# A change to a kernel

A Trainium2 kernel in raw Bass. Each change is traced through the code before it is run; then its result is given, and at the end why.

## The inputs

From the reference program:

~~~python
D_MODEL = 1024
BATCH = 1
SEQ = 256
DEPTH = 2
N_A_LAYERS = DEPTH // 2
N_B_LAYERS = DEPTH - N_A_LAYERS
POOL_WINDOWS = (2, 4, 8, 16)
N_POOL_GROUPS = len(POOL_WINDOWS)
POOL_GROUP = D_MODEL // N_POOL_GROUPS
HEAD_DIM = 64
N_HEADS = D_MODEL // HEAD_DIM
MOBA_BLOCK = 256
MOBA_TOPK = 3
Q_BLOCK = 128
NUM_BUCKETS = 32
MAX_DISTANCE = 128
D_FF = -(-8 * D_MODEL // (3 * 256)) * 256
EPS = 1e-6
DEPTH_2 = 1
CTX_LEN = 256
GRID_W = 64
HG_HEADS = 4
HG_DK = 128
HG_DV = 128
HG_KEY_WIDTH = HG_HEADS * HG_DK
HG_WIDTH = HG_HEADS * HG_DV
HG_CHUNK = 16
CM_CHUNK = 128
CM_GROUPS = 4
CM_WIDTH = 512
CM_GROUP_DIM = CM_WIDTH // CM_GROUPS
ROWS_PER_CHUNK = CM_CHUNK // GRID_W
SPLIT_IDX = (HG_KEY_WIDTH, 2 * HG_KEY_WIDTH, 3 * HG_KEY_WIDTH, 3 * HG_KEY_WIDTH + HG_WIDTH,
             3 * HG_KEY_WIDTH + 2 * HG_WIDTH, 3 * HG_KEY_WIDTH + 2 * HG_WIDTH + 2 * CM_WIDTH)
D_IN = 3 * HG_KEY_WIDTH + 2 * HG_WIDTH + 2 * CM_WIDTH + 2 * D_MODEL
N_EXPERTS = 64
TOP_K = 8
def setup_inputs(seed=0):
    out = dict(first_inputs(seed))
    for name, value in second_inputs(seed + 1).items():
        if name != "x":
            out[name + "_2"] = value
    return out
def setup_inputs(seed=0):
    import zlib
    import numpy as np
    out = dict(_drawn_inputs(seed))
    spreads = {}
    factors = {'ctx_2': 4.952,
     'c_ctx_2': 5.013,
     'g_post_ffn_2': 4.032,
     'lb_logits_2': 6.733,
     'g_hgrn_out_2': 2.775,
     'cm_ln_b_2': 5.651}
    for name, (base, spread) in spreads.items():
        noise = np.random.default_rng([zlib.crc32(name.encode()), seed]).standard_normal(out[name].shape)
        drawn = base * np.exp(spread * noise) if base else spread * noise
        out[name] = jnp.asarray(drawn.astype(out[name].dtype))
    for name, factor in factors.items():
        out[name] = (out[name] * factor).astype(out[name].dtype)
    return out
~~~

## The kernel

This version passes the check below. Parts that the changes do not touch are left out, as marked.

~~~python
import math
from contextlib import ExitStack, contextmanager
import numpy as np
import concourse.bass as bass
from concourse import mybir
P = 128
T = 256
NT = T // P
D = 1024
KD = D // P
D_FF = 2816
HID = 256
# ... lines 13 to 16 left out
HEADS = 16
# ... lines 18 to 31 left out
FEAT = {}
# ... lines 33 to 35 left out
    FEAT[_name] = (_at, _at + _n)
# ... lines 37 to 94 left out
    def add(self, name, k=1):
        self.n[name] = self.n.get(name, 0) + k
# ... lines 97 to 107 left out
def program(nc, stream, x, ctx, feat, rows, consts, pool_c, causal_c, buckets_c, rel_bias, w_router, w_spatial, out):
# ... lines 109 to 112 left out
    with es:
# ... lines 114 to 134 left out
        pool_m, pool_s, oneh, rb, rv, _ = place(
# ... lines 136 to 141 left out
        h2_hi, h2_lo, _ = place(att_end, ("h2_hi", [P, KD, T], f32r), ("h2_lo", [P, KD, T], f32r))
        ada_out, end = place(att_end, ("ada_out", [4, 6 * D]))
        bias, _ = place(size - 4 * HEADS * T, ("bias", [P, HEADS, T]))
        assert end <= size - 4 * HEADS * T
        fin_g, _ = place(unit_end, ("fin_g", [P, D]))
        tail = (size - 4 * (2 * 512 + 2 * D + NT * MOE_UNITS) - 64) // 32 * 32
        s0, gt1, gt2, comb, _ = place(
# ... lines 149 to 158 left out
        zf_c, _ = place(o_dir_at, ("zf_c", [P, 2, NT, 512]))
        zv_c, _ = place(ki_at, ("zv_c", [P, NT, 512]))
# ... lines 161 to 163 left out
        sgl, u_tok, vl, ga, gb, g_hi, g_lo, ln_g, ln_b, wst, sq, st8, st8b, mean, end = place(
# ... lines 165 to 169 left out
        (wr, wr_hi, wr_lo, br, sc, sel, best, gsc, gm8, gkeep, gkeep2, t64, wsum, _) = place(
            unit_end, ("wr", [P, KD, EXPERTS]), ("wr_hi", [P, KD, EXPERTS], f32r), ("wr_lo", [P, KD, EXPERTS], f32r),
            ("br", [P, EXPERTS]), ("sc", [P, NT, EXPERTS]), ("sel", [P, NT, EXPERTS]), ("best", [P, NT, 8, 8]),
            ("gsc", [P, NT, 8]), ("gm8", [P, NT, 8]), ("gkeep", [P, NT, 8]), ("gkeep2", [P, NT, 8]),
            ("t64", [P, NT, EXPERTS]), ("wsum", [P, NT]))
        ps = es.enter_context(nc.psum_tensor("ps", [P, 8, 512], f32))
# ... lines 176 to 195 left out
        hi_ready, lo_ready, piece_used = sem("hi_ready"), sem("lo_ready"), sem("piece_used")
        g_free = sem("g_free")
        x_ready, rms_ready, xn_ready = sem("x_ready"), sem("rms_ready"), sem("xn_ready")
        t_done, h_hi, h_lo = sem("t_done"), sem("h_hi"), sem("h_lo")
        silu_ready, act_ready, act_t, act_hi = sem("silu_ready"), sem("act_ready"), sem("act_t"), sem("act_hi")
        dve_step, act_step = sem("dve_step"), sem("act_step")
# ... lines 202 to 217 left out
        (sc_e, sc_t, sc_x, sc_m, sc_at, sc_ats, sc_r, sc_kh, sc_kk, sc_u, sc_o, sc_end, sc_flip, sc_sum) = (
            sem(n) for n in ("sc_e", "sc_t", "sc_x", "sc_m", "sc_at", "sc_ats", "sc_r", "sc_kh", "sc_kk", "sc_u",
                             "sc_o", "sc_end", "sc_flip", "sc_sum"))
        silu_g, gelu_r, gate_r = sem("silu_g"), sem("gelu_r"), sem("gate_r")
        (m_ms, m_rms, m_a, m_at, m_ahi, m_alo, m_v, m_z, m_b, m_bt, m_bhi, m_blo) = (
            sem(n) for n in ("m_ms", "m_rms", "m_a", "m_at", "m_ahi", "m_alo", "m_v", "m_z", "m_b", "m_bt", "m_bhi",
# ... lines 224 to 237 left out
        def _(sp):
# ... lines 239 to 245 left out
            sp.dma_start(ft[:, :], feat).then_inc(in_first, 16)
# ... lines 247 to 261 left out
        def _(pool):
# ... lines 263 to 288 left out
            nc.gpsimd.tensor_tensor(lbr[:, :, 0, :], lbr[:, :, 0, :], lbr[:, :, 1, :], ALU.subtract).then_inc(lb_diff, 1)
            pool.wait_ge(gate_ready, 1)
            for g, dst in enumerate((gt1, gt2)):
                nc.gpsimd.tensor_tensor(dst[:, :], dst[:, :], gate_rows[:, g, :], ALU.add).then_inc(pool_step, 1)
                pool.wait_ge(pool_step, g + 1)
                nc.gpsimd.tensor_tensor(dst[:, :], dst[:, :], gate_rows[:, 2 + g, :], ALU.mult).then_inc(gates_done, 1)
            pool.wait_ge(cx_ready, 2)
            nc.gpsimd.memset(ats[:, :, :], 0.0).then_inc(ats_zero, 1)
            pool.wait_ge(sc_sum, 2)
            row(ln_g[:, :], "ln_g").then_inc(in_merge, 16)
            row(ln_b[:, :], "ln_b").then_inc(in_merge, 16)
            pool.dma_start(wst[:, :, :].rearrange("p g q -> p (g q)"), w_spatial).then_inc(in_merge, 16)
# ... lines 301 to 304 left out
        def _(pe):
# ... lines 306 to 313 left out
            def done(last):
                last.then_inc(piece_used, 1)
# ... lines 316 to 318 left out
            def tok(k, t):
                return (slice(None), k, slice(t * P, (t + 1) * P))
            def free_fill():
                if pos.i is not None or pos.n.get("fill", 0) >= 2:
                    pe.wait_ge(g_free, pos("fill", -1))
            def chunk(hi, lo, kts=tuple(range(KD)), banks=None, waits=True):
                if banks is None:
                    free_fill()
                    b = pos.n.get("fill", 0) % 2
                    banks = (2 * b, 2 * b + 1)
                    pos.add("fill")
                for j in range(len(kts) // 2):
                    slot = piece()
                    for jj in range(2):
                        k = kts[2 * j + jj]
                        if waits:
                            wait_h(k)
                        for t in range(NT):
                            c = slice(jj * 512, (jj + 1) * 512)
                            last = three(ps[:, banks[t], :], hi[tok(k, t)], lo[tok(k, t)], w_hi[:, slot, c],
                                         w_lo[:, slot, c], k == kts[0], k == kts[-1])
                    done(last)
            def chunk_t(hi, lo):
                free_fill()
                b = pos.n["fill"] % 2
                pos.add("fill")
                for j in range(KD // 2):
                    slot = piece()
                    for jj in range(2):
                        k = 2 * j + jj
                        wait_h(k)
                        for m in range(4):
                            c = slice(jj * 512 + m * P, jj * 512 + (m + 1) * P)
                            o = ps[:, 2 * b + m // 2, (m % 2) * T:(m % 2 + 1) * T]
                            start = k == 0 and m % 2 == 0
                            pe.matmul(o, w_hi[:, slot, c], hi[:, k, :], start=start, stop=False, skip_group_check=True)
                            pe.matmul(o, w_lo[:, slot, c], hi[:, k, :], start=False, stop=False, skip_group_check=True)
# ... lines 356 to 372 stand in the diff
                b = pos.n["fill"] % 2
                slot = piece()
                for jj in range(2):
                    k = 2 * j + jj
                    for t in range(NT):
                        c = slice(jj * 512, (jj + 1) * 512)
                        last = three(ps[:, 2 * b + t, :], x_hi[tok(k, t)], x_lo[tok(k, t)], w_hi[:, slot, c],
                                     w_lo[:, slot, c], k == 0, k == KD - 1)
                done(last)
                if j == 3:
                    pos.add("fill")
            def unit_t(b):
                pe.wait_ge(act_ready, pos("act", 2))
                pos.add("act", 2)
                for j in range(2):
                    for t in range(NT):
                        last = pe.transpose(ps[:, 2 * b, j * T + t * P:j * T + (t + 1) * P],
                                            a_tok[:, t, j * P:(j + 1) * P], ident)
                last.then_inc(act_t, 1)
            def down(fills, stop=False):
                for j in range(2):
                    slot = piece()
                    pe.wait_ge(g_free, pos("fill", -fills))
                    for t in range(NT):
                        for h in range(2):
                            c = slice(h * 512, (h + 1) * 512)
# ... lines 399 to 401 left out
            def unit_step():
                for j in range(3):
                    gu(j)
                unit_t((pos.n["fill"] - 1) % 2)
                gu(3)
                down(1)
            def units(loops, peeled):
# ... lines 409 to 412 left out
                for b in range(4):
                    pe.matmul(ps[:, 4 + b, :], zero[:, :], x_hi[:, 0:2, :].rearrange("p k t -> p (k t)"),
                              start=True, stop=False, skip_group_check=True)
                for _ in range(peeled):
                    unit_step()
                with pos.loop(pe, loops, UNITS_PER | {"h": 0, "xn": 0}):
                    for _ in range(2):
                        unit_step()
                unit_t((pos.n["fill"] - 1) % 2)
# ... lines 422 to 424 left out
            pm0 = pool_m[:, 0:4 * T].rearrange("p (w t) -> p w t", w=4)
            pm1 = pool_m[:, 4 * T:].rearrange("p (w t) -> p w t", w=4)
            pe.wait_ge(xn_ready, 2)
            for j in range(4):
                for kk in range(2):
                    k = 2 * j + kk
                    o = ps[:, 4 + j, kk * T:(kk + 1) * T]
                    pe.matmul(o, xn[:, 0, k * P:(k + 1) * P], pm0[:, j, :], start=True, stop=False)
# ... lines 433 to 436 left out
            for j in range(2):
                slot = piece()
                for g in range(2):
                    grp = 2 * j + g
                    for kk in range(2):
                        wait_h(2 * grp + kk)
# ... lines 443 to 465 left out
            pe.wait_ge(g_free, pos("fill"))
# ... lines 467 to 505 left out
            def modulation(c):
                if c:
                    pe.wait_ge(ada_copied, c)
                for k in range(KD):
                    if k % 2 == 0:
                        slot = piece()
                    cols = slice((k % 2) * 512, (k % 2 + 1) * 512)
# ... lines 513 to 538 left out
            for c in range(2):
                chunk(x_hi, x_lo, banks=(4 + c, 6 + c), waits=False)
# ... lines 541 to 568 left out
            for _ in range(2):
                chunk(x_hi, x_lo)
            pe.wait_ge(g_free, pos("fill"))
            pe.wait_ge(cx_ready, 2)
            for r, (src, at) in enumerate(((xn, 1), (zv, 1), (zq, 2))):
                if at == 2:
                    pe.wait_ge(silu_g, 1)
                for t in range(NT):
                    s_ = xn[:, t, 0:512] if r == 0 else src[:, 0, t, :]
# ... lines 578 to 580 left out
            for g in range(4):
# ... lines 582 to 593 left out
                for h in range(GLA_HEADS):
                    c = slice(h * P, (h + 1) * P)
# ... lines 596 to 602 left out
                for h in range(GLA_HEADS):
# ... lines 604 to 606 left out
                    for lev, half in enumerate((CHUNK, 2 * CHUNK, 4 * CHUNK), 1):
# ... lines 608 to 612 left out
                if a == 0:
                    pe.wait_ge(sc_kk, d + 1)
                    for h in range(GLA_HEADS):
                        c = slice(h * P, (h + 1) * P)
                        last = pe.matmul(ps[:, 3, c], kh[:, c], zv[:, d, 0, c], start=True, stop=True)
                    last.then_inc(sc_u, 1)
                pe.wait_ge(sc_ats, g + 1)
                for h in range(GLA_HEADS):
                    c = slice(h * P, (h + 1) * P)
                    pe.matmul(ps[:, 4, c], ats[:, h, :], zv[:, d, a, c], start=True, stop=False)
                    state = s0[:, d, c] if a == 0 else s1[:, h, :]
                    last = pe.matmul(ps[:, 4, c], qp[:, h, :], state, start=False, stop=True)
                last.then_inc(sc_o, 1)
            pe.wait_ge(sc_end, 4)
            for t in range(NT):
# ... lines 628 to 663 stand in the diff
                chunk(x_hi, x_lo, banks=(4 + c, 6 + c), waits=False)
            pos.add("h", 8)
            norm_t()
            pe.wait_ge(r_w, 2)
            for k in range(KD):
                wait_h(k)
            for t in range(NT):
                for k in range(KD):
                    last = three(ps[:, t, 0:EXPERTS], x_hi[tok(k, t)], x_lo[tok(k, t)], wr_hi[:, k, :],
                                 wr_lo[:, k, :], k == 0, k == KD - 1)
# ... lines 674 to 677 left out
        def _(act):
            pos = Pos()
            def step(ins):
                ins.then_inc(act_step, 1)
                pos.add("step")
                act.wait_ge(act_step, pos("step"))
            def prep(k):
                for _ in range(k):
# ... lines 686 to 693 left out
                    if pos.i is not None or n >= RING:
                        act.wait_ge(piece_used, pos("piece", 1 - RING))
                    nc.scalar.activation(w_hi[:, n % RING, :], raw[:, n % RAW, :], ACT.Copy).then_inc(hi_ready, 1)
                    pos.add("piece")
            def ahead():
                prep(min(pos.n.get("pe", 0) + RING, N_PIECES) - pos.n.get("piece", 0))
            def root(parts, version=None, div=D):
                for t in range(NT):
                    if version is not None:
                        act.wait_ge(x_ready, version - 1 + t)
                    step(nc.scalar.activation(xn[:, t, :], parts[t], ACT.Square, accum_out=ss[:, t:t + 1]))
                nc.scalar.activation(rms[:, :], ss[:, :], ACT.Sqrt, scale=1.0 / div, bias=eps[:, :]).then_inc(
                    rms_ready, 1)
            def norm_hi(targets):
                for n, (dst, gain, shift) in enumerate(targets):
                    for j in range(4):
# ... lines 710 to 713 left out
                        for k in (2 * j, 2 * j + 1):
                            src = ps[:, 4 + j, (k % 2) * T:(k % 2 + 1) * T]
                            if gain is None:
                                ins = nc.scalar.activation(dst[:, k, :], src, ACT.Copy)
                            elif shift is None:
                                ins = nc.scalar.activation(dst[:, k, :], src, ACT.Copy, scale=gain[:, k:k + 1])
                            else:
                                ins = nc.scalar.activation(dst[:, k, :], src, ACT.Identity, scale=gain[:, k:k + 1],
                                                           bias=shift[:, k:k + 1])
                            ins.then_inc(h_hi, 1)
                    pos.add("h", 8)
                pos.add("t_done", 4)
            def unit_silu(b):
                act.wait_ge(piece_used, pos("pe"))
                if pos.i is not None or pos.n.get("act", 0) > 0:
                    act.wait_ge(act_ready, pos("act"))
                for t in range(NT):
                    nc.scalar.activation(sg[:, t, :], ps[:, 2 * b + t, 0:HID], ACT.Silu).then_inc(silu_ready, 1)
                pos.add("act", 2)
            def unit_hi(b):
                act.wait_ge(act_t, pos("t", 1))
                pos.add("t")
                nc.scalar.activation(a_hi[:, :, :], ps[:, 2 * b, :].rearrange("p (j t) -> p j t", j=2),
                                     ACT.Copy).then_inc(act_hi, 1)
# ... lines 738 to 759 left out
            def gates(zf, d, z):
                act.wait_ge(g_free, Z0 + z)
                step(nc.scalar.activation(zk[:, d, :, :], zf[:, d, :, :], ACT.Sigmoid, scale=-1.0))
                nc.scalar.activation(zf[:, d, :, :], zf[:, d, :, :], ACT.Sigmoid).then_inc(sig_ready, 1)
# ... lines 764 to 776 left out
            nc.scalar.activation(csil[:, :, :].rearrange("p k c -> p (k c)"), vec("c"), ACT.Silu).then_inc(c_silu, 1)
# ... lines 778 to 781 left out
            def after_chunks(k):
                for _ in range(k):
                    pos.add("pe", 4)
                    ahead()
# ... lines 786 to 795 left out
            for b in range(4):
# ... lines 797 to 801 left out
                nc.scalar.activation(pt0[:, :, :], ps[:, base + 1:base + 3, :].rearrange("p a (h q) -> p (a h) q", h=2),
                                     ACT.Copy).then_inc(pt0_ready, 1)
                if b < 3:
                    exps(b + 1)
                after_chunks(1)
                act.wait_ge(pv_done, b + 1)
                nc.scalar.activation(x_hi[:, 2 * b:2 * b + 2, :],
                                     ps[:, 6, :].rearrange("p (k t) -> p k t", k=2), ACT.Copy).then_inc(o_hi, 1)
                after_chunks(1)
            after_chunks(2)
            root([x_tok[:, t, :] for t in range(NT)], XR_WO)
            norm_hi([(x_hi, vec("norm_ffn1"), None)])
# ... lines 814 to 816 left out
            ahead()
            norm_hi([(x_hi, gains[:, 1, :], mod[:, :, 1])])
# ... lines 819 to 821 left out
            nc.scalar.activation(lb[:, :, :], lbr[:, :, 0, :], ACT.Sigmoid).then_inc(lb_ready, 1)
            after_chunks(1)
            root([x_tok[:, t, :] for t in range(NT)], XR_FIN)
            after_chunks(1)
# ... lines 826 to 829 left out
            after_chunks(1)
            norm_hi([(x_hi, gains[:, 0, :], mod[:, :, 0])])
            after_chunks(1)
# ... lines 833 to 836 left out
            after_chunks(3)
            gates(zf, 0, 7)
            nc.scalar.activation(zq[:, 0, :, :], zq[:, 0, :, :], ACT.Silu).then_inc(silu_g, 1)
            log(zf, 0, 3)
            act.wait_ge(flip_ready, 1)
            step(nc.scalar.activation(zk[:, 1, :, :], zf[:, 1, :, :], ACT.Sigmoid, scale=-1.0))
            nc.scalar.activation(zf[:, 1, :, :], zf[:, 1, :, :], ACT.Sigmoid).then_inc(sig_ready, 1)
            log(zf, 1, 4)
            for g in range(4):
# ... lines 846 to 848 left out
                for h in range(GLA_HEADS):
                    act.wait_ge(sc_e, 5 * g + h + 1)
                    nc.scalar.activation(ex[:, :, h, :], ps[:, 2 + h, :].rearrange("p (l t) -> p l t", l=4),
                                         ACT.Exp).then_inc(sc_x, 1)
                    nc.scalar.activation(ki[:, h, :], ps[:, 2 + h, 0:P], ACT.Exp, scale=-1.0).then_inc(sc_x, 1)
                act.wait_ge(sc_e, 5 * g + 5)
                nc.scalar.activation(qp[:, :, :], ps[:, 6, :].rearrange("p (h t) -> p h t", h=4),
                                     ACT.Exp).then_inc(sc_x, 1)
                if a == 0:
# ... lines 858 to 883 stand in the diff
            norm_hi([(x_hi, None, None)])
            for _ in range(2):
                pos.add("pe", 4)
                ahead()
            act.wait_ge(piece_used, pos("pe"))
            root([ps[:, 4 + 2 * t:6 + 2 * t, :].rearrange("p a b -> p (a b)") for t in range(NT)])
            root([x_tok[:, t, :] for t in range(NT)], XR_MIX)
            norm_hi([(x_hi, gains[:, 2, :], mod[:, 24:, 0])])
            act.wait_ge(r_mm, 1)
            nc.scalar.activation(sc[:, :, :], ps[:, 0:2, 0:EXPERTS], ACT.Sigmoid).then_inc(r_sig, 1)
            units(32, 0)
            act.wait_ge(piece_used, pos("pe"))
            root([ps[:, 4 + 2 * t:6 + 2 * t, :].rearrange("p a b -> p (a b)") for t in range(NT)])
        @block.vector
        def _(dve):
            pos = Pos()
            def step(ins):
                ins.then_inc(dve_step, 1)
                pos.add("step")
                dve.wait_ge(dve_step, pos("step"))
            def prep(k):
                for _ in range(k):
                    n = pos.n.get("piece", 0)
                    dve.wait_ge(hi_ready, pos("piece", 1))
                    nc.vector.tensor_tensor(w_lo[:, n % RING, :], raw[:, n % RAW, :],
                                            w_hi[:, n % RING, :].bitcast(f32), ALU.subtract).then_inc(lo_ready, 1)
                    pos.add("piece")
            def ahead():
                prep(min(pos.n.get("pe", 0) + RING, N_PIECES) - pos.n.get("piece", 0))
# ... lines 913 to 916 left out
            def norm_x(src):
                inverse()
                for t in range(NT):
                    nc.vector.tensor_scalar(xn[:, t, :], src[:, t, :], rstd[:, t:t + 1], None,
                                            ALU.mult).then_inc(xn_ready, 1)
            def norm_lo(targets):
                for dst_hi, dst, gain, shift in targets:
                    for k in range(KD):
                        dve.wait_ge(h_hi, pos("h", 2 * (k // 2) + 2))
                        src = ps[:, 4 + k // 2, (k % 2) * T:(k % 2 + 1) * T]
                        high = dst_hi[:, k, :].bitcast(f32)
                        if gain is None:
                            ins = nc.vector.tensor_tensor(dst[:, k, :], src, high, ALU.subtract)
                        elif shift is None:
                            ins = nc.vector.scalar_tensor_tensor(dst[:, k, :], src, gain[:, k:k + 1], high, ALU.mult,
                                                                 ALU.subtract)
                        else:
                            tmp = xn[:, 0, 0:T]
                            if k:
                                dve.wait_ge(h_lo, pos("h", k))
                            step(nc.vector.tensor_scalar(tmp, src, gain[:, k:k + 1], shift[:, k:k + 1], ALU.mult,
                                                         ALU.add))
                            ins = nc.vector.tensor_tensor(dst[:, k, :], tmp, high, ALU.subtract)
                        ins.then_inc(h_lo, 1)
                    pos.add("h", 8)
            def wide(t):
                return ps[:, 4 + 2 * t:6 + 2 * t, :].rearrange("p a b -> p (a b)")
            def add_residual():
                dve.wait_ge(piece_used, pos("pe"))
                for t in range(NT):
                    nc.vector.tensor_tensor(x_tok[:, t, :], x_tok[:, t, :], wide(t), ALU.add).then_inc(x_ready, 1)
            def unit_act(b, weight):
                for t in range(NT):
                    dve.wait_ge(silu_ready, pos("act", t + 1))
                    up = ps[:, 2 * b + t, HID:2 * HID]
                    if weight is None:
                        ins = nc.vector.tensor_tensor(a_tok[:, t, :], sg[:, t, :], up, ALU.mult)
                    else:
                        ins = nc.vector.scalar_tensor_tensor(a_tok[:, t, :], sg[:, t, :], comb[:, t, weight], up,
                                                             ALU.mult, ALU.mult)
                    ins.then_inc(act_ready, 1)
                pos.add("act", 2)
            def unit_lo(b):
                dve.wait_ge(act_hi, pos("t", 1))
                pos.add("t")
                nc.vector.tensor_tensor(a_lo[:, :, :], ps[:, 2 * b, :].rearrange("p (j t) -> p j t", j=2),
                                        a_hi[:, :, :].bitcast(f32), ALU.subtract).then_inc(g_free, 1)
# ... lines 964 to 985 left out
            def copy_queries(c):
                b = pos.n["fill"] % 2
                pos.add("fill")
                dve.wait_ge(piece_used, pos("pe"))
                k = slice(4 * c, 4 * c + 4)
                for r, dst in ((slice(0, DH), q_even), (slice(DH, P), q_odd)):
                    ins = nc.vector.tensor_copy(dst[r, k, :], ps[r, 2 * b:2 * b + 2, :].rearrange(
                        "p a (k t) -> p (a k) t", k=2))
                    if r.start:
                        ins.then_inc(g_free, 1)
                    else:
                        step(ins)
            def copy_fill(dst, transposed=False):
                b = pos.n["fill"] % 2
                pos.add("fill")
                dve.wait_ge(piece_used, pos("pe"))
                src = ps[:, 2 * b:2 * b + 2, :]
                if transposed:
                    src = src.rearrange("p a (k t) -> p (a k) t", k=2)
                nc.vector.tensor_copy(dst, src).then_inc(g_free, 1)
# ... lines 1006 to 1013 left out
            dve.wait_ge(piece_used, pos("pe"))
            for t in range(NT):
                step(nc.vector.tensor_tensor(xn[:, t, :], ps[:, 2 * t:2 * t + 2, :].rearrange("p a b -> p (a b)"),
                                             pool_s[:, :], ALU.mult))
                nc.vector.tensor_tensor(x_tok[:, t, :], x_tok[:, t, :], xn[:, t, :], ALU.add).then_inc(x_ready, 1)
# ... lines 1019 to 1025 left out
            nc.vector.tensor_tensor(ad[:, :, 2:4], csil[:, :, :], ad[:, :, 0:2].bitcast(f32),
                                    ALU.subtract).then_inc(ad_ready, 1)
# ... lines 1028 to 1054 left out
            def copy_modulation(c):
                pos.add("pe", 4)
                ahead()
                dve.wait_ge(piece_used, pos("pe"))
                nc.vector.tensor_copy(ada_out[:, c * 512:(c + 1) * 512], ps[0:4, 7, :]).then_inc(ada_copied, 1)
            raw_scores(0)
            for b in range(4):
# ... lines 1062 to 1066 left out
                nc.vector.tensor_tensor(p1, p1, rr[:, 4:8].unsqueeze(2).to_broadcast([P, 4, T]),
                                        ALU.mult).then_inc(p_ready, 1)
# ... lines 1069 to 1077 left out
                nc.vector.tensor_tensor(x_lo[:, 2 * b:2 * b + 2, :],
                                        ps[:, 6, :].rearrange("p (k t) -> p k t", k=2),
                                        x_hi[:, 2 * b:2 * b + 2, :].bitcast(f32), ALU.subtract).then_inc(o_lo, 1)
# ... lines 1081 to 1083 left out
            for m in (slice(0, 16), slice(24, 40)):
                parts = ps[:, 7, 4 * m.start:4 * m.stop].rearrange("p (m c) -> p m c", c=4)
# ... lines 1086 to 1089 left out
            for n, (g, m, c) in enumerate((("g_pre_mix", 8, 0), ("g_pre_mix", 8, 1), ("g_pre_ffn", 32, 0))):
                ins = nc.vector.scalar_tensor_tensor(gains[:, n, :], mod[:, m:m + 8, c], 1.0, vec(g), ALU.add, ALU.mult)
                if n < 2:
                    step(ins)
                else:
                    ins.then_inc(mod_ready, 1)
# ... lines 1096 to 1112 left out
            for t in range(NT):
                nc.vector.scalar_tensor_tensor(x_tok[:, t, :], x_tok[:, t, :], rstd[:, t:t + 1], fin_g[:, :],
                                               ALU.mult, ALU.mult).then_inc(x_ready, 1)
            def take(dst):
                pos.add("pe", 4)
                ahead()
                b = pos.n["fill"] % 2
                pos.add("fill")
                dve.wait_ge(piece_used, pos("pe"))
                nc.vector.tensor_copy(dst, ps[:, 2 * b:2 * b + 2, :]).then_inc(g_free, 1)
# ... lines 1123 to 1136 left out
            take(zf_c[:, 0, :, :])
            norm_x(x_tok)
            take(zf_c[:, 1, :, :])
            dve.wait_ge(lb_ready, 1)
            step(nc.vector.tensor_scalar(oml[:, :, :], lb[:, :, :], -1.0, 1.0, ALU.mult, ALU.add))
            forget(zf_c, 0, 1)
            forget(zf_c, 1, 2)
            take(zv_c[:, :, :])
            norm_lo([(x_hi, x_lo, gains[:, 0, :], mod[:, :, 0])])
            dve.wait_ge(gates_done, 2)
            take(zf[:, 0, :, :])
            for d in range(2):
                for t in range(NT):
                    dve.wait_ge(cx_exp, 2 * d + t + 1)
                    nc.vector.tensor_tensor(kc(d, t), kc(d, t), zk[:, d, t, :], ALU.mult).then_inc(cx_k, 1)
            take(xn[:, :, 0:512])
# ... lines 1153 to 1155 left out
            for dst in (zv[:, 0, :, :], zq[:, 0, :, :]):
                take(dst)
            forget(zf, 0, 3)
            for r, dst in enumerate((zf, zv, zq)):
                dve.wait_ge(flip_mm, r + 1)
                nc.vector.tensor_copy(dst[:, 1, :, :], ps[:, 2 * r:2 * r + 2, :]).then_inc(flip_ready, 1)
            forget(zf, 1, 4)
            dve.wait_ge(ats_zero, 1)
            for g in range(4):
# ... lines 1165 to 1171 left out
                for dst, src in ((ex[:, 0, :, :], qt), (ki[:, :, :], kt), (qp[:, :, :], qt)):
                    nc.vector.tensor_tensor(dst, dst, src, ALU.mult).then_inc(sc_m, 1)
                for lev, half in enumerate((CHUNK, 2 * CHUNK, 4 * CHUNK), 1):
                    for side, src in ((1, qt), (0, kt)):
                        dst = ex[:, lev, :, :].rearrange("p h (b s u) -> p h b s u", s=2, u=half)[:, :, :, side, :]
                        part = src.rearrange("p h (b s u) -> p h b s u", s=2, u=half)[:, :, :, side, :]
                        nc.vector.tensor_tensor(dst, dst, part, ALU.mult).then_inc(sc_m, 1)
# ... lines 1179 to 1181 left out
                if a == 0:
                    dve.wait_ge(sc_kh, d + 1)
                    nc.vector.tensor_tensor(kh[:, :], kh[:, :], zk[:, d, 0, :], ALU.mult).then_inc(sc_kk, 1)
                    dve.wait_ge(sc_u, d + 1)
                    for h in range(GLA_HEADS):
                        c = slice(h * P, (h + 1) * P)
                        step(nc.vector.scalar_tensor_tensor(s1[:, h, :], s0[:, d, c], dt[:, h, :], ps[:, 3, c],
                                                            ALU.mult, ALU.add))
                dve.wait_ge(sc_o, g + 1)
                nc.vector.tensor_copy(o_dir[:, d, a, :], ps[:, 4, :]).then_inc(sc_end, 1)
            dve.wait_ge(sc_flip, 1)
# ... lines 1193 to 1211 stand in the diff
            step(nc.vector.tensor_scalar(mean[:, :], mean[:, :], -1.0 / CM, None, ALU.mult))
            for t in range(NT):
# ... lines 1214 to 1219 stand in the diff
                step(nc.vector.scalar_tensor_tensor(vl[:, t, :], vl[:, t, :], rstd[:, t:t + 1], ln_g[:, :], ALU.mult,
                                                    ALU.mult))
                ins = nc.vector.tensor_tensor(vl[:, t, :], vl[:, t, :], ln_b[:, :], ALU.add)
                if t == 0:
# ... lines 1224 to 1257 stand in the diff
                ahead()
            def gated_residual(gate, ready):
                inverse()
                for t in range(NT):
                    step(nc.vector.scalar_tensor_tensor(xn[:, t, :], wide(t), rstd[:, t:t + 1], gate[:, :], ALU.mult,
                                                        ALU.mult))
                    nc.vector.tensor_tensor(x_tok[:, t, :], x_tok[:, t, :], xn[:, t, :], ALU.add).then_inc(ready, 1)
            gated_residual(gt1, x_ready)
            norm_x(x_tok)
            dve.wait_ge(in_router, 32)
            step(nc.vector.tensor_copy(wr_hi[:, :, :], wr[:, :, :]))
            nc.vector.tensor_tensor(wr_lo[:, :, :], wr[:, :, :], wr_hi[:, :, :].bitcast(f32), ALU.subtract
                                    ).then_inc(r_w, 2)
            norm_lo([(x_hi, x_lo, gains[:, 2, :], mod[:, 24:, 0])])
# ... lines 1272 to 1284 left out
            step(nc.vector.tensor_scalar(gkeep2[:, :, :], gkeep2[:, :, :], BIG, -BIG, ALU.mult, ALU.add))
# ... lines 1286 to 1293 left out
            step(nc.vector.tensor_tensor(t64[:, :, :], t64[:, :, :], sc[:, :, :], ALU.mult))
            step(nc.vector.reduce_sum(wsum[:, :], t64[:, :, :], AXX))
            step(nc.vector.reciprocal(wsum[:, :], wsum[:, :]))
            for t in range(NT):
                step(nc.vector.tensor_scalar(comb[:, t, 0:EXPERTS], t64[:, t, :], wsum[:, t:t + 1], ROUTED_SCALE,
                                             ALU.mult, ALU.mult))
# ... lines 1300 to 1302 left out
def kernel(**inputs):
    import concourse.bacc as _bacc
    from concourse.bass_utils import run_bass_kernel_spmd as _run
    nc, arrays, _ = assemble(_bacc, inputs)
    r = _run(nc, [arrays], core_ids=[0])
    return r.results[0]["out_dram"].reshape(1, T, D)
def stream_of(a):
    pieces = []
    def cols(w, c0, width=512):
        k = w.shape[0] // P
        part = w[:, c0:c0 + width].reshape(k // 2, 2, P, width)
        pieces.extend(part.transpose(0, 2, 1, 3).reshape(k // 2, P, 2 * width))
# ... lines 1315 to 1331 left out
    for c in range(4):
        cols(a["w_kv"], c * 512)
    for c in range(2):
        cols(a["w_q"][0], c * 512)
    for c in range(ADA_CHUNKS):
        cols(a["w_ada_2"][0], c * 512)
    for c in range(2):
        cols(a["w_o"][0], c * 512)
    ffn(1)
    w_in = a["w_in_2"][0]
    for c in (1, 2, 3):
# ... lines 1343 to 1351 stand in the diff
    out = np.empty((len(pieces) // 2, P, 2, PIECE), np.float32)
    for n, p in enumerate(pieces):
        out[n // 2, :, n % 2, :] = p
    return out.reshape(len(pieces) // 2, P, 2 * PIECE)
def layouts(a):
    consts, pool, causal, buckets = constants()
    feat = np.zeros((P, NFEAT), np.float32)
    def vec(name, v):
        lo, hi = FEAT[name]
        feat[:, lo:hi] = v.reshape(hi - lo, P).T
# ... lines 1362 to 1368 left out
    vec("g_hgrn", a["g_hgrn_out_2"][0])
    vec("b_ada", a["b_ada_2"][0])
    lo, hi = FEAT["b_spatial"]
    feat[:, lo:hi] = a["b_spatial_2"][0]
    lo, hi = FEAT["c"]
    feat[:, lo:hi] = np.stack([a["c_2"][0].reshape(KD, P).T, a["c_ctx_2"].reshape(KD, P).T], 2).reshape(P, 2 * KD)
# ... lines 1375 to 1387 left out
def assemble(bacc, inputs):
# ... lines 1389 to 1394 left out
    args["out"] = nc.dram_tensor("out_dram", (T, D), mybir.dt.float32, kind="ExternalOutput").ap()
    program(nc, **args)
    return nc, arrays, args
~~~

## The check

Each version is built for the chip and then run in the instruction-level simulator with its race detector on. The run must end, and the outputs must be finite and agree with the reference within bounds. A version can fail by a data race, a semaphore race, a deadlock, NaN or inf, wrong values, a read of memory that it has not written, or a refusal by the build. The simulator fills memory that was never written with NaN and refuses most reads of bytes that still belong to an earlier tile.

## Change 1, to the kernel above

~~~diff
--- before.py
+++ after.py
@@ -356,17 +356,17 @@
                             last = pe.matmul(o, w_hi[:, slot, c], lo[:, k, :], start=False, stop=k == KD - 1,
                                              skip_group_check=True)
                     done(last)
-            def norm_t():
+            def norm_t(parts=1):
                 for j in range(4):
                     for kk in range(2):
                         for t in range(NT):
-                            if j == 0 and kk == 0:
-                                pe.wait_ge(xn_ready, pos("xn", t + 1))
+                            if j % (4 // parts) == 0 and kk == 0:
+                                pe.wait_ge(xn_ready, pos("xn", NT * (j * parts // 4) + t + 1))
                             k = 2 * j + kk
                             last = pe.transpose(ps[:, 4 + j, kk * T + t * P:kk * T + (t + 1) * P],
                                                 xn[:, t, k * P:(k + 1) * P], ident)
                     last.then_inc(t_done, 1)
-                pos.add("xn", 2)
+                pos.add("xn", NT * parts)
             def gu(j):
                 if j == 0:
                     free_fill()
@@ -628,36 +628,40 @@
                 last = pe.matmul(ps[:, 5 + 1 - t, :], const("flip"), o_dir[:, 1, t, :], start=True, stop=True)
             last.then_inc(sc_flip, 1)
             pe.wait_ge(sc_sum, 2)
-            for _ in range(7):
+            for _ in range(3):
                 chunk(x_hi, x_lo)
-            pos.add("h", 8)
-            pe.wait_ge(g_free, pos("fill"))
             pe.wait_ge(m_a, 1)
             for t in range(NT):
                 for h in range(GLA_HEADS):
-                    last = pe.transpose(ps[:, h // 2, (h % 2) * T + t * P:(h % 2) * T + (t + 1) * P],
+                    last = pe.transpose(ps[:, 4 + h // 2, (h % 2) * T + t * P:(h % 2) * T + (t + 1) * P],
                                         o_dir[:, 0, t, h * P:(h + 1) * P], ident)
             last.then_inc(m_at, 1)
+            for _ in range(2):
+                chunk(x_hi, x_lo)
             pe.wait_ge(in_merge, 48)
             pe.wait_ge(m_v, 1)
             for t in range(NT):
                 for g in range(GLA_HEADS):
                     c = slice(g * P, (g + 1) * P)
-                    last = pe.matmul(ps[:, 2 + t, c], wst[:, g, :], vl[:, t, c], start=True, stop=True)
+                    last = pe.matmul(ps[:, 6 + t, c], wst[:, g, :], vl[:, t, c], start=True, stop=True)
             last.then_inc(m_z, 1)
+            chunk(x_hi, x_lo)
             pe.wait_ge(m_b, 1)
+            pe.wait_ge(m_alo, 1)
             for t in range(NT):
                 for h in range(GLA_HEADS):
                     last = pe.transpose(ps[:, 4 + h // 2, (h % 2) * T + t * P:(h % 2) * T + (t + 1) * P],
                                         u_tok[:, t, h * P:(h + 1) * P], ident)
             last.then_inc(m_bt, 1)
-            pe.wait_ge(m_alo, 1)
+            chunk(x_hi, x_lo)
+            pos.add("h", 8)
             pe.wait_ge(m_blo, 1)
             for c in range(2):
                 chunk(g_hi, g_lo, (0, 1, 2, 3), (4 + c, 6 + c), waits=False)
-            for c in range(2):
+                if c == 0:
+                    pe.wait_ge(g_free, pos("fill"))
                 chunk(g_hi, g_lo, (4, 5, 6, 7), (c, 2 + c), waits=False)
-            norm_t()
+            norm_t(2)
             for k in range(KD):
                 wait_h(k)
             for c in range(2):
@@ -858,26 +862,34 @@
                     act.wait_ge(sc_r, d + 1)
                     nc.scalar.activation(kh[:, :], ps[:, 2, :], ACT.Exp).then_inc(sc_kh, 1)
             act.wait_ge(sc_sum, 2)
-            for c, (dst, fn, ready) in enumerate((
-                    (sgl[:, :, :], ACT.Silu, silu_g), (u_tok[:, :, :], ACT.Gelu_apprx_tanh, gelu_r),
-                    (vl[:, :, :], ACT.Gelu_apprx_tanh, gelu_r), (ga[:, :, 0:512], ACT.Sigmoid, gate_r),
-                    (ga[:, :, 512:], ACT.Sigmoid, gate_r), (gb[:, :, 0:512], ACT.Sigmoid, gate_r),
-                    (gb[:, :, 512:], ACT.Sigmoid, gate_r))):
-                pos.add("pe", 4)
-                ahead()
+            def function(c, dst, fn, ready):
                 act.wait_ge(g_free, Z0 + 8 + c)
                 nc.scalar.activation(dst, dst, fn).then_inc(ready, 1)
             act.wait_ge(m_ms, 1)
             nc.scalar.activation(st8b[:, :], st8[:, :], ACT.Sqrt, scale=1.0 / P, bias=eps[:, :]).then_inc(m_rms, 1)
+            after_chunks(1)
+            function(0, sgl[:, :, :], ACT.Silu, silu_g)
+            after_chunks(1)
+            function(1, u_tok[:, :, :], ACT.Gelu_apprx_tanh, gelu_r)
+            after_chunks(1)
+            function(2, vl[:, :, :], ACT.Gelu_apprx_tanh, gelu_r)
             act.wait_ge(m_at, 1)
             ga_, _ = FEAT["g_hgrn"]
-            nc.scalar.activation(g_hi[:, 0:4, :], ps[:, 0:2, :].rearrange("p a (h t) -> p (a h) t", h=2), ACT.Copy,
+            nc.scalar.activation(g_hi[:, 0:4, :], ps[:, 4:6, :].rearrange("p a (h t) -> p (a h) t", h=2), ACT.Copy,
                                  scale=ft[:, ga_:ga_ + 1]).then_inc(m_ahi, 1)
+            after_chunks(1)
             act.wait_ge(m_ms, 2)
             nc.scalar.activation(rms[:, :], ss[:, :], ACT.Sqrt, scale=1.0 / CM, bias=eps[:, :]).then_inc(m_rms, 1)
+            function(3, ga[:, :, 0:512], ACT.Sigmoid, gate_r)
+            after_chunks(1)
+            function(4, ga[:, :, 512:], ACT.Sigmoid, gate_r)
+            after_chunks(1)
+            function(5, gb[:, :, 0:512], ACT.Sigmoid, gate_r)
             act.wait_ge(m_bt, 1)
             nc.scalar.activation(g_hi[:, 4:8, :], ps[:, 4:6, :].rearrange("p a (h t) -> p (a h) t", h=2),
                                  ACT.Copy).then_inc(m_bhi, 1)
+            after_chunks(1)
+            function(6, gb[:, :, 512:], ACT.Sigmoid, gate_r)
             for _ in range(4):
                 pos.add("pe", 2)
                 ahead()
@@ -1193,19 +1205,25 @@
             for t in range(NT):
                 nc.vector.tensor_tensor(o_dir[:, 0, t, :], o_dir[:, 0, t, :], ps[:, 5 + t, :],
                                         ALU.add).then_inc(sc_sum, 1)
-            for dst in (sgl[:, :, :], u_tok[:, :, :], vl[:, :, :], ga[:, :, 0:512], ga[:, :, 512:], gb[:, :, 0:512],
-                        gb[:, :, 512:]):
-                take(dst)
             o = o_dir[:, 0, :, :]
             o8 = o.rearrange("p t (h n) -> p (t h) n", h=GLA_HEADS)
             sq8 = sq[:, :, :].rearrange("p t (h n) -> p (t h) n", h=GLA_HEADS)
+            dve.wait_ge(sc_sum, 2)
             step(nc.vector.tensor_tensor(sq[:, :, :], o, o, ALU.mult))
             nc.vector.reduce_sum(st8[:, :], sq8, AXX).then_inc(m_ms, 1)
             dve.wait_ge(m_rms, 1)
             step(nc.vector.reciprocal(st8b[:, :], st8b[:, :]))
             step(nc.vector.tensor_tensor(o8, o8, st8b[:, :].unsqueeze(2).to_broadcast([P, 8, P]), ALU.mult))
+            take(sgl[:, :, :])
             dve.wait_ge(silu_g, 2)
             nc.vector.tensor_tensor(o, o, sgl[:, :, :], ALU.mult).then_inc(m_a, 1)
+            take(u_tok[:, :, :])
+            take(vl[:, :, :])
+            gh, _ = FEAT["g_hgrn"]
+            dve.wait_ge(m_ahi, 1)
+            nc.vector.scalar_tensor_tensor(g_lo[:, 0:4, :], ps[:, 4:6, :].rearrange("p a (h t) -> p (a h) t", h=2),
+                                           ft[:, gh:gh + 1], g_hi[:, 0:4, :].bitcast(f32), ALU.mult,
+                                           ALU.subtract).then_inc(m_alo, 1)
             dve.wait_ge(gelu_r, 2)
             dve.wait_ge(in_merge, 48)
             step(nc.vector.reduce_sum(mean[:, :], vl[:, :, :], AXX))
@@ -1214,6 +1232,7 @@
                 step(nc.vector.tensor_scalar(vl[:, t, :], vl[:, t, :], mean[:, t:t + 1], None, ALU.add))
             step(nc.vector.tensor_tensor(sq[:, :, :], vl[:, :, :], vl[:, :, :], ALU.mult))
             nc.vector.reduce_sum(ss[:, :], sq[:, :, :], AXX).then_inc(m_ms, 1)
+            take(ga[:, :, 0:512])
             dve.wait_ge(m_rms, 2)
             step(nc.vector.reciprocal(rstd[:, :], rms[:, :]))
             for t in range(NT):
@@ -1224,34 +1243,34 @@
                     step(ins)
                 else:
                     ins.then_inc(m_v, 1)
-            gh, _ = FEAT["g_hgrn"]
-            dve.wait_ge(m_ahi, 1)
-            nc.vector.scalar_tensor_tensor(g_lo[:, 0:4, :], ps[:, 0:2, :].rearrange("p a (h t) -> p (a h) t", h=2),
-                                           ft[:, gh:gh + 1], g_hi[:, 0:4, :].bitcast(f32), ALU.mult,
-                                           ALU.subtract).then_inc(m_alo, 1)
+            take(ga[:, :, 512:])
             dve.wait_ge(m_z, 1)
             bs, _ = FEAT["b_spatial"]
             for t in range(NT):
                 for g in range(GLA_HEADS):
                     c = slice(g * P, (g + 1) * P)
-                    ins = nc.vector.scalar_tensor_tensor(u_tok[:, t, c], ps[:, 2 + t, c], ft[:, bs + g:bs + g + 1],
+                    ins = nc.vector.scalar_tensor_tensor(u_tok[:, t, c], ps[:, 6 + t, c], ft[:, bs + g:bs + g + 1],
                                                          u_tok[:, t, c], ALU.add, ALU.mult)
                     if t == 1 and g == 3:
                         ins.then_inc(m_b, 1)
                     else:
                         step(ins)
+            take(gb[:, :, 0:512])
             dve.wait_ge(m_bhi, 1)
             nc.vector.tensor_tensor(g_lo[:, 4:8, :], ps[:, 4:6, :].rearrange("p a (h t) -> p (a h) t", h=2),
                                     g_hi[:, 4:8, :].bitcast(f32), ALU.subtract).then_inc(m_blo, 1)
-            for _ in range(4):
-                pos.add("pe", 2)
-                ahead()
-            dve.wait_ge(gate_r, 4)
-            dve.wait_ge(piece_used, pos("pe"))
-            for t in range(NT):
-                for src, gate in ((wide(t), ga), (ps[:, 2 * t:2 * t + 2, :].rearrange("p a b -> p (a b)"), gb)):
-                    step(nc.vector.tensor_tensor(gate[:, t, :], gate[:, t, :], src, ALU.mult))
-                nc.vector.tensor_tensor(xn[:, t, :], ga[:, t, :], gb[:, t, :], ALU.add).then_inc(xn_ready, 1)
+            take(gb[:, :, 512:])
+            for c in range(2):
+                for _ in range(2):
+                    pos.add("pe", 2)
+                    ahead()
+                dve.wait_ge(gate_r, 3 + c)
+                dve.wait_ge(piece_used, pos("pe"))
+                cols = slice(c * 512, (c + 1) * 512)
+                for t in range(NT):
+                    for bank, gate in ((4 + c + 2 * t, ga), (c + 2 * t, gb)):
+                        step(nc.vector.tensor_tensor(gate[:, t, cols], gate[:, t, cols], ps[:, bank, :], ALU.mult))
+                    nc.vector.tensor_tensor(xn[:, t, cols], ga[:, t, cols], gb[:, t, cols], ALU.add).then_inc(xn_ready, 1)
             norm_lo([(x_hi, x_lo, None, None)])
             for _ in range(2):
                 pos.add("pe", 4)
@@ -1343,9 +1362,11 @@
         cols(w_in, c * 512)
     for c in (1, 2, 3, 0, 4, 5, 6, 7, 8, 9, 10):
         cols(w_in, c * 512)
-    for w in (a["w_branch_a_2"][0], a["w_branch_b_2"][0], a["w_out_2"][0]):
-        for c in range(2):
-            cols(w, c * 512)
+    for c in range(2):
+        cols(a["w_branch_a_2"][0], c * 512)
+        cols(a["w_branch_b_2"][0], c * 512)
+    for c in range(2):
+        cols(a["w_out_2"][0], c * 512)
     egu, edn = a["w_expert_gu_2"][0], a["w_expert_down_2"][0]
     units([(egu[e], 0, HID) for e in range(EXPERTS)] + [(a["w_shared_gu_2"][0], 0, HID)],
           [(edn[e], 0) for e in range(EXPERTS)] + [(a["w_shared_down_2"][0], 0)])
~~~

### Trace

1. The diff, hunk by hunk.
 - `norm_t(parts=1)`: the `xn_ready` waits move to every `4 // parts` value of `j`, and `pos.add("xn", NT * parts)`. It writes PSUM banks 4 to 7.
 - PE merge: the seven chunks split 3/2/1/1. The o_dir transposes move from banks 0,1 to 4,5, and the spatial matmuls from 2,3 to 6,7. The branch chunks interleave a(0), b(0), a(1), b(1), then `norm_t(2)`.
 - ACT: seven `function` calls interleave with `after_chunks(1)`, and g_hi[0:4] reads banks 4:6.
 - DVE: the `take` calls spread out, g_lo[0:4] moves earlier, and the merge product runs in two column halves with four `xn_ready` increments.
 - `stream_of`: branch a and b columns interleave.

2. Does the stream order match the PE order? The stream gives a c0, b c0, a c1, b c1, then `w_out`. PE runs `chunk(g_hi, g_lo, (0, 1, 2, 3), (4 + c, 6 + c)...)` then `chunk(g_hi, g_lo, (4, 5, 6, 7), (c, 2 + c)...)` for each c. Each takes two pieces (`len(kts) // 2`), and a 512-row weight gives two pieces per column chunk. They match.

3. Does the interleaving deadlock? Call the seven chunks 0 to 6 and the fill count at entry F.
 - PE passes `sc_sum` and runs chunk 0 on pieces already prepared. DVE squares o, raises `m_ms` to 1, and ACT answers with `m_rms`. ACT `after_chunks(1)` waits for chunk 0 to be used and prepares hi for the next pieces. DVE `take(sgl)` prepares their lo, copies and raises `g_free`. ACT `function(0)` gives `silu_g`, so DVE raises `m_a`.
 - Middle: `take(u_tok)` and `take(vl)` feed chunks 2 and 3. PE finishes chunk 2, passes `m_a` and raises `m_at`. ACT writes g_hi and `m_ahi`, and DVE writes g_lo and `m_alo`. ACT's next `after_chunks` needs chunk 3, whose lo came with `take(vl)`. DVE raises `m_ms` to 2 before `take(ga[:, :, 0:512])`, and ACT answers before `function(3)`. Chunk 4 gets its lo from that take. PE then needs `m_v`, which DVE raises without needing another PE chunk.
 - Last: `m_z`, then `m_b`, then `take(gb[:, :, 0:512])`, which supplies chunk 6's lo. PE finishes chunk 5 and passes `m_b` and `m_alo`. ACT has `m_bt`, then `m_bhi`, and DVE then has `m_blo` and `take(gb[:, :, 512:])`. ACT's seventh `after_chunks` waits only for chunk 6.
 No cycle appears. The `raw` refills sit on left-out lines, but at each ACT prepare DVE's next take does not depend on that prepare finishing in a later order, so no stall is visible.

4. Do fills keep their banks apart? A chunk with fill count F+n waits `g_free` at F+n-1, so the chunk two fills earlier has been copied. The fills use banks 0 to 3 only. The side work uses 4 to 7, so it no longer touches the fill banks.

5. Are the side banks reused in order?
 - Banks 4,5 for o_dir: DVE has read 5 and 6 in the `sc_sum` adds, which precede `m_a`; bank 4 was read before `sc_end`.
 - Banks 6,7 for the spatial product are read before `m_b`.
 - The u_tok transposes into 4,5 wait on `pe.wait_ge(m_alo, 1)`; g_lo was the last reader, after ACT's g_hi copy. That wait closes this place.
 - a(0) into banks 4,6 and a(1) into 5,7 follow `m_blo` and `m_b`.
 - b(0) into 0,2 follows `pe.wait_ge(g_free, pos("fill"))`, which covers all seven takes.

6. Do the gate waits cover the gates? `gate_r` counts ga first half, ga second half, gb first half, gb second half. Half c=0 needs counts 1 and 3 and waits 3. Half c=1 needs counts 2 and 4 and waits 4. `piece_used` covers a(c) and b(c), as DVE adds two pieces twice per half. The DVE reads for c=0 are banks 4,6 and 0,2. Those for c=1 are banks 5,7 and 1,3. While DVE reads half 0, PE writes 5,7,1,3, which are different banks.

7. Is `norm_t(2)` ordered after those reads? Its waits by hand:
 - j=0, kk=0: `xn_ready` at base + 1 (t=0) and base + 2 (t=1). These are the two increments of half c=0.
 - j=1: `1 % 2` is 1, so no wait.
 - j=2: base + 3 and base + 4, after half c=1.
 - j=3: no wait.
 For the data this is right: j=0,1 use k=0..3, columns 0 to 511 of xn. DVE's concurrent write of columns 512 to 1023 is disjoint.
 For the banks, j=0 writes bank 4, which half 0 has read. j=1 writes `ps[:, 4 + j, ...]`, bank 5. Bank 5 holds a(1) for t=0, and its reader is `ps[:, bank, :]` with `bank = 4 + c + 2 * t` = 5 in half c=1.

8. Does anything else order that read before the j=1 transposes? After base + 2 on `xn_ready`, DVE still has to run two `ahead()` calls, `dve.wait_ge(gate_r, 4)` and the `piece_used` wait for b(1). Only then does it read bank 5. PE finishes b(1) and proceeds to `norm_t(2)` with no semaphore from half 1 until j=2. The first signal of half c=1 is `xn_ready` base + 3, so no printed wait lies between. `t_done` goes from PE outward and holds nothing back.
 The DVE read of bank 5 waits for b(1) itself, while PE needs only the four transposes of j=0 before it starts on bank 5. So the read and the overwrite are unordered, and they are likely close in time. The Trainium skill's PSUM page says two engines on one bank and quadrant at once are not arbitrated but raise a collision error, and its rule is to guard PSUM by bank and quadrant with semaphores. A late read would also take transposed xn in place of the branch product.

9. Remaining places. Bank 6 at j=2 and bank 7 at j=3 follow base + 4, so half 1 has finished; they are safe. `pos.add("xn", 4)` agrees with the four increments, so later `xn_ready` waits keep their counts. ACT's `norm_hi` writes x_hi after `t_done`, and the last readers of x_hi were the seven chunks, earlier on PE. The placement of `sq`, `st8` and `g_hi` is on left-out lines and is not judged.

10. Weighing: the build has no new shape or illegal operand, and the semaphore chain ends. The single fault is PSUM bank 5: PE's j=1 transposes against DVE's half-1 multiply, ordered by nothing. It exists on every schedule, since no semaphore path connects the two, and the race detector should meet it before the wrong values are compared. A data race on PSUM is forecast.

Verdict before the run: it fails with a data race (chance of passing: 4 in 100).

### Result

The version failed with a data race.

~~~text
PsumBankConflict: PSUM bank conflict (core 0): DVE READ(ps) and the earlier PE WRITE(ps) both use PSUM bank 5, partitions 0-31, and nothing orders them: the earlier instruction is PE instruction #3805 and engine DVE is only synchronized with PE instructions through #3797.
Prior Instruction I-3645 :  PE Matmult out=[dt.float32@ps_set+2944:[[4096, 128], [1, 128]]] in=[dt.float32@cst_56_set:[[1408, 128], [1, 128]], dt.float32@xn_55_set+1408:[[2048, 128], [1, 128]]] start_tensor_calc=True stop_tensor_calc=True is_transpose=True tile_size=(128, 128) tile_position=(0, 0)  update:S[t_done]++1
Current Instruction I-6430 : DVE TensorTensor wait:S[piece_used]>=278 out=[dt.float32@ga_118_set+512:[[2048, 128], [1, 512]]] in=[dt.float32@ga_118_set+512:[[2048, 128], [1, 512]], dt.float32@ps_set+2560:[[4096, 128], [1, 512]]] op=AluOpType.mult  update:S[dve_step]++1
~~~

## Trying a fix

Steps 7 and 8 found it: PE I-3645 (#3805) is the last j=1 transpose into bank 5, and DVE I-6430 (`ps_set+2560`) is half c=1's read. DVE is synchronized through #3797 only. Each half of branch a needs the two banks that its half of `norm_t(2)` overwrites.

~~~diff
--- before.py
+++ after.py
@@ -658,5 +658,5 @@
             pe.wait_ge(m_blo, 1)
             for c in range(2):
-                chunk(g_hi, g_lo, (0, 1, 2, 3), (4 + c, 6 + c), waits=False)
+                chunk(g_hi, g_lo, (0, 1, 2, 3), (4 + 2 * c, 5 + 2 * c), waits=False)
                 if c == 0:
                     pe.wait_ge(g_free, pos("fill"))
@@ -1269,5 +1269,5 @@
                 cols = slice(c * 512, (c + 1) * 512)
                 for t in range(NT):
-                    for bank, gate in ((4 + c + 2 * t, ga), (c + 2 * t, gb)):
+                    for bank, gate in ((4 + 2 * c + t, ga), (c + 2 * t, gb)):
                         step(nc.vector.tensor_tensor(gate[:, t, cols], gate[:, t, cols], ps[:, bank, :], ALU.mult))
                     nc.vector.tensor_tensor(xn[:, t, cols], ga[:, t, cols], gb[:, t, cols], ALU.add).then_inc(xn_ready, 1)
~~~

Half 0 now reads banks 4 and 5 before `xn_ready` base + 1 and base + 2, which gate j=0 and j=1. Half 1 reads 6 and 7 before base + 3 and base + 4, which gate j=2 and j=3. `m_blo` and `m_b` still free the banks for branch a, and no count or piece order changes. The risk is a fault later in the run or on left-out lines that the stop hid. Chance of passing: 90 in 100.

The patched version passed the check.

The patched version passes: the `norm_t(2)` transposes and the half-wise reads of branch a no longer conflict in the simulator; it was not run on a chip. The patch cures the fault by placement alone. It adds no wait and gives up no part of the change: half 1 of the product may still run beside the `j` = 0 and 1 transposes. No other printed place needs the same mend.

## Why change 1 failed

The deciding rule is in the Trainium skill's PSUM page: two engines on one bank and quadrant at once collide, without arbitration. The signal waited for must therefore come after the other engine's reads of the bank about to be overwritten, not only after the writes of the data consumed. Before the change `norm_t()` waited at `j` = 0 for both token tiles, each signalled after all its PSUM reads. A chip's result could be wrong too (not run), also because PE may overwrite an unread product.

The trace in hindsight. The forecast was right. Step 8 decided it, after step 7 listed which `j` values wait. Step 9 is wrong about bank 6: the first `t` = 0 transpose at `j` = 2 follows only base + 3, as step 7 lists, not base + 4, so half 1 need not have finished. In the failing version bank 6 is safe for another reason: it holds branch a's half 0 for `t` = 1, which DVE reads before base + 2. Step 3 says which take prepares which chunk; that depends on the value of `RING`, on a left-out line, so its deadlock answer rested partly on a guess. The patched version keeps that interleaving unchanged and ends, which settles the doubt in the simulator.

To carry over. When one wait for all producers is split into partial waits, list for each part which PSUM banks it overwrites and check that a signal awaited there or earlier follows every read of those banks by another engine, as well as the writes of the data it consumes.
